# Conformer convolution block with residual layer norm and routed top-2 experts

A Trainium2 kernel in raw Bass, and a series of changes to it. Each change is traced through the code, then its result is given.

The kernel runs a gated pointwise convolution, a 31-tap depthwise convolution, a second pointwise projection and a layer norm. It then routes 256 tokens to two of 32 experts each and normalises the sum. Weights stream by DMA through the slots of `ring`; GpSimd, ScalarE and VectorE form high and low parts, taps and statistics, and the tensor engine does matmuls and transposes in the eight banks of `ps`. Experts are taken four at a time by `quad`: rows are gathered with `pick`, passed through gate, up and down products, and the result `y` is combined through `pickT` into `ps_add` and added to `h`. Every engine has its own instruction stream, and counting semaphores such as `add_ps`, `added`, `y_sb` and `rows_sum_in` order producers and consumers.

## The inputs

The reference program's inputs, by name, type and shape:

~~~text
x: float32 [1, 256, 2048]
meta_tokens: float32 [16, 2048]
ln_mix_g: float32 [1, 2048]
ln_mix_b: float32 [1, 2048]
ln_ffn_g: float32 [1, 2048]
ln_ffn_b: float32 [1, 2048]
conv_pw1_w: float32 [1, 2048, 4096]
conv_pw1_b: float32 [1, 4096]
conv_dw_w: float32 [1, 31, 2048]
conv_dw_b: float32 [1, 2048]
conv_ln_g: float32 [1, 2048]
conv_ln_b: float32 [1, 2048]
conv_pw2_w: float32 [1, 2048, 2048]
conv_pw2_b: float32 [1, 2048]
mla_wdq: float32 [0, 2048, 512]
mla_q_norm_g: float32 [0, 512]
mla_wuq: float32 [0, 512, 3072]
mla_wdkv: float32 [0, 2048, 320]
mla_kv_norm_g: float32 [0, 256]
mla_wukv: float32 [0, 256, 4096]
mla_wo: float32 [0, 2048, 2048]
hgrn_w_in: float32 [0, 2048, 8192]
hgrn_lb_logits: float32 [1, 2048]
hgrn_norm_g: float32 [0, 128]
hgrn_wo: float32 [0, 2048, 2048]
router_w: float32 [2048, 32]
router_b: float32 [32]
moe_w_gate: float32 [1, 32, 2048, 512]
moe_w_up: float32 [1, 32, 2048, 512]
moe_w_down: float32 [1, 32, 512, 2048]
~~~

## The kernel

This version passes the check below. Parts that the changes do not touch are left out, as marked.

~~~python
import concourse.bass as bass
from concourse import mybir
from concourse.bass import ds
from contextlib import ExitStack
D = 2048
SEQ = 256
META = 16
LEN = META + SEQ
TAPS = 31
E = 32
GROUPS = 4
PER = E // GROUPS
FF = 512
P = 128
KT = D // P
TT = SEQ // P
SLOTS = 64
BLOCKS = SEQ // SLOTS
ALPHA = 2.0 ** 0.25
LN_EPS = 1e-5
PAD = TAPS - 1 - META
PAR = 5 + TAPS
RING = 12
RAW = 4
PARTS = 4
W1_CHUNKS = 2 * KT
W_CHUNKS = W1_CHUNKS + KT
QUAD = 4
QUADS = E // QUAD
PW2_LEAD = 2
MID_QUAD = 4
N_CONSTS = 9
BEGUN = 2
SUMMED = 4
DVE_TAPS = TAPS - BEGUN - SUMMED
AHEAD = 8
WARM = 22
AFTER_LOGITS = 12
TERMS = 17
PAIR_OF = (0, 1, 2, 1)
TILE_OPS = DVE_TAPS + 3
SHIFT_TILES = KT - 2
SHIFTED = ((0, 4), (4, 8), (8, 12), (12, 14))
SQUARED = ((0, 4), (4, 8), (14, 15), (8, 12), (12, 14), (15, 16))
NORMED = ((0, 1), (1, 2), (2, 4), (4, 8), (8, 12), (12, 16))
def build(nc, xT_in, x_in, par_in, w1, w2, b2, ln1_g, ln1_b, ln2_g, ln2_b, rw_in, rb_in, wg, wu, wd, out):
    f32, bf16, u32, i32 = mybir.dt.float32, mybir.dt.bfloat16, mybir.dt.uint32, mybir.dt.int32
    f32r = mybir.dt.float32r
    ALU, ACT, AX = mybir.AluOpType, mybir.ActivationFunctionType, mybir.AxisListType
    ctx = ExitStack()
    with ctx:
        def sb(name, shape, dt=f32):
            return ctx.enter_context(nc.sbuf_tensor(name, shape, dt))
        def sem(name):
            return ctx.enter_context(nc.semaphore(name))
        def under(name, shape):
            with nc.sbuf_tensor(name, shape, f32r) as tensor:
                return tensor
        with nc.sbuf_tensor("ring_r", [P, RING, 2048], f32r) as ring_r, \
                nc.sbuf_tensor("xT_r", [P, KT, LEN], f32r) as xT_r:
# ... lines 61 to 130 left out
        def by_k(t, g):
            return h[:, t, g * 1024:(g + 1) * 1024].rearrange("p (n c) -> p c n", c=8)
# ... lines 133 to 140 left out
        ps = ctx.enter_context(nc.psum_tensor("ps", [P, 8, 512], f32))
        def running(j):
            bank = 7 - j % 2
            return ps[:, bank, 0:SEQ], ps[:, bank, SEQ:2 * SEQ]
        def products_of(j):
            return terms[:, SUMMED * (j % 2):SUMMED * (j % 2) + SUMMED, :]
# ... lines 147 to 158 left out
        SCALED_BANK = (6, 7, 3, 4)
        ROWS_BANK = (6, 4)
# ... lines 161 to 187 left out
        centred = sem("centred")
        squared = sem("squared")
        var_in = sem("var_in")
        root = sem("root")
        var_ready = sem("var_ready")
        root_made = sem("root_made")
        pool_steps = sem("pool_steps")
        scaled = sem("scaled")
        silu_c = sem("silu_c")
        pw2 = sem("pw2")
        step = sem("step")
        cols_s = sem("cols_in")
        rows_sum_in, sums_ps, sums_sb = sem("rows_sum_in"), sem("sums_ps"), sem("sums_sb")
        raw_sb = sem("raw_sb")
        rows_ps = sem("rows_ps")
        normed = sem("normed")
        hT_ps = sem("hT_ps")
        hT_sb = sem("hT_sb")
        h_hi_s, h_lo_s = sem("h_hi"), sem("h_lo")
        logits_T = sem("logits_T")
        logits = sem("logits")
        logit_sb = sem("logit_sb")
        logit_sum = sem("logit_sum")
        scores_s = sem("scores")
        routed_s = sem("routed_s")
# ... lines 213 to 236 left out
        def wait(eng, s, value):
            if isinstance(value, int) and value <= 0:
                return
            eng.wait_ge(s, value)
        w1_v = w1.rearrange("(k p) n -> p k n", p=P)
        DVE_LOWS = (1,)
        def low_made(eng, n):
            if isinstance(n, int) and n <= max(DVE_LOWS):
                if n in DVE_LOWS:
                    eng.wait_ge(w_lo_dve, DVE_LOWS.index(n) + 1)
                else:
                    eng.wait_ge(w_lo, n + 1 - sum(m < n for m in DVE_LOWS))
            else:
                eng.wait_ge(w_lo, n + 1 - len(DVE_LOWS))
        def raw_slot(n):
            return n % RAW
        def hi_slot(n):
            return RAW + 2 * (n % PARTS)
        def lo_slot(n):
            return RAW + 2 * (n % PARTS) + 1
# ... lines 257 to 259 left out
        LOADS = [("gate", 0, 0), ("up", 0, 2), ("gate", 1, 4), ("up", 1, 6), ("down", 0, 8), ("down", 1, 10)]
        def landed_before(s):
            return W_CHUNKS // RAW if s < RAW else 0
        def chunk_used(eng, s, items):
            if not (isinstance(items, int) and items <= 0):
                eng.wait_ge(freed[s], items)
        def last_use(kind, s):
            return s // 4 * 4 + 3 if kind != "down" else s + 1
        def in_halves(n):
            return isinstance(n, int) and n == 1
        def normed_in(k):
            return [a <= k < b for a, b in NORMED].index(True)
        def in_advance(n):
            return isinstance(n, int) and n == 2
        def n_is_first(n):
            return isinstance(n, int) and n == 0
        UP_END, DOWN_END = 7, 11
        def expert_of(m):
            return m % E
        def block_of(m):
            return m // E
        def load_quads(eng):
            eng.wait_ge(pairs_s, 1)
            return eng.value_load(quads_i[0:1, 0:1], min_val=QUADS, max_val=BLOCKS * QUADS)
        def load_last(eng):
            return eng.value_load(quads_i[0:1, 1:2], min_val=QUADS - 1, max_val=BLOCKS * QUADS - 1)
        def load_late(eng):
            return eng.value_load(quads_i[0:1, 3:4], min_val=MID_QUAD, max_val=(BLOCKS - 1) * QUADS + MID_QUAD)
        def load_late_adds(eng):
            return eng.value_load(quads_i[0:1, 4:5], min_val=16 * MID_QUAD - 8,
                                  max_val=16 * ((BLOCKS - 1) * QUADS + MID_QUAD) - 8)
        def load_last_adds(eng):
            return eng.value_load(quads_i[0:1, 2:3], min_val=16 * (QUADS - 1) - 8, max_val=16 * (BLOCKS * QUADS - 1) - 8)
        @block.sync
        def _(sp):
# ... lines 295 to 305 left out
            def pw2_chunk(k):
                n = W1_CHUNKS + k
                low_made(sp, n - RAW)
                sp.dma_start(ring[:, raw_slot(n), :], w2[k * P:(k + 1) * P, :]).then_inc(arrived[raw_slot(n)], 16)
            xT_v = xT_in.rearrange("(k p) t -> p k t", p=P)
            pw1_chunks(0, xT_v)
            sp.dma_start(b2_cols[:, :], b2.rearrange("o (p k) -> (o p) k", k=KT)).then_inc(b2_s, 16)
            sp.dma_start(rw[:, :], rw_in).then_inc(rw_s, 16)
            sp.dma_start(rb[:, :], rb_in.broadcast_to([P, E])).then_inc(rb_s, 16)
            for dst, src in ((gain_cols, ln1_g), (bias_cols, ln1_b)):
                sp.dma_start(dst[:, :], src.rearrange("o (k p) -> p (o k)", p=P),
                             allow_slow_non_contiguous=True).then_inc(cols_s, 16)
            for dst, src in ((gain_k, ln1_g), (bias_k, ln1_b)):
                sp.dma_start(dst[:, :].rearrange("p (g c) -> p g c", g=2),
# ... lines 320 to 330 left out
            for k in range(RAW, KT):
                pw2_chunk(k)
            def expert_chunks(n, e, q, ends=False):
                for kind, a, s in LOADS:
                    if ends and kind == "down":
# ... lines 336 to 375 left out
            def quad(i):
                for q in range(QUAD):
                    expert_chunks(QUAD * i + q, expert_of(QUAD * i + q), q)
# ... lines 379 to 389 left out
            for q in range(QUAD):
                expert_chunks(QUAD * last + q, E - QUAD + q, q, ends=(q == QUAD - 1))
            sp.wait_ge(freed[UP_END], QUAD * last + QUAD)
            sp.dma_start(gain, ln2_g.broadcast_to([P, D])).then_inc(gain2_s, 16)
            sp.dma_start(bias, ln2_b.broadcast_to([P, D])).then_inc(bias2_s, 16)
            for t, c in ((1, 0), (1, 1), (1, 2), (0, 0), (1, 3), (0, 1), (0, 2), (0, 3)):
                cols = slice(c * 512, (c + 1) * 512)
# ... lines 397 to 400 left out
        def _(pool):
            n_marks = [0]
            def mark(ins):
                n_marks[0] += 1
                ins.then_inc(marks, 1)
                pool.wait_ge(marks, n_marks[0])
            def const(ins):
                ins.then_inc(consts, 1)
# ... lines 409 to 426 left out
            def low(n, c):
                pool.wait_ge(w_hi, n + 1)
                nc.gpsimd.tensor_tensor(ring_r[:, lo_slot(c), :], ring[:, raw_slot(c), :],
                                        ring_r[:, hi_slot(c), :].bitcast(f32), ALU.subtract).then_inc(w_lo, 1)
            def pool_sum(tile, j):
# ... lines 432 to 437 left out
                nc.gpsimd.tensor_tensor(part[:, 0, :], part[:, 0, :], part[:, 1, :], ALU.add
                                        ).then_inc(pool_steps if last else pooled, 1)
                if last:
                    pool.wait_ge(pool_steps, KT + 1)
                    nc.gpsimd.tensor_tensor(part[:, 0, :], part[:, 0, :], shift, ALU.subtract).then_inc(pooled, 1)
            def low_pass(i, tiles=4):
                for j in range(tiles):
                    low(8 * i + 2 * j + PARTS, 2 * j % 4)
                    low(8 * i + 2 * j + 1 + PARTS, (2 * j + 1) % 4)
                    pool_sum(4 * i + j, j)
            def shift_tiles(a, b):
                pool.wait_ge(kept, b)
                pool.wait_ge(shifted, 1)
                part = conv[:, a:b, :]
                nc.gpsimd.tensor_tensor(part, part, shift.rearrange("p (o t) -> p o t", o=1)
                                        .broadcast_to([P, b - a, SEQ]), ALU.subtract).then_inc(centred, 1)
            def inverse_root(count, dst, var):
                pool.wait_ge(var_ready, count)
                nc.gpsimd.tensor_tensor(dst, var, minus_half[:, 0:dst.shape[1]], ALU.pow).then_inc(root_made, 1)
            for n in range(PARTS):
                if n not in DVE_LOWS:
# ... lines 459 to 486 left out
        def _(act):
            def preload(func):
                act.preload_act_table(func)
            def high(n, c):
                act.wait_ge(arrived[raw_slot(c)], 16 * (n - c) // RAW + 16 * (c // RAW) + 16)
                wait(act, w_used, n - PARTS + 1)
                nc.scalar.activation(ring_r[:, hi_slot(c), :], ring[:, raw_slot(c), :], ACT.Copy
                                     ).then_inc(w_hi, 1)
# ... lines 495 to 508 left out
                    def gate():
                        act.wait_ge(w_used, 2 * tile + 2)
                        wait(act, made, tile - 1)
                        nc.scalar.activation(glu_sig[:, j % 2, :], ps[:, 2 * PAIR_OF[j] + 1, 0:LEN], ACT.Sigmoid,
                                             bias=par[:, ds(at + 1, 1)]).then_inc(glu_s, 1)
# ... lines 514 to 541 left out
            def keep_before(i, j):
                tile = 4 * i + j - 1
                act.wait_ge(taps, tile * TILE_OPS + TILE_OPS)
                nc.scalar.activation(conv[:, ds(tile, 1), :].rearrange("p o t -> p (o t)"),
                                     running((j + 3) % 4)[1], ACT.Copy).then_inc(kept, 1)
# ... lines 547 to 589 left out
            act.wait_ge(logits, 1)
            nc.scalar.activation(logit_parts[:, 0:P], ps[:, 0, 0:P], ACT.Copy).then_inc(logit_sb, 1)
            def high_rows(n):
                t, g = n % 2, n // 2
                act.wait_ge(normed, t + 1)
                nc.scalar.activation(h_hi[:, t, 8 * g:8 * g + 8, :], by_k(t, g), ACT.Copy).then_inc(h_hi_s, 1)
# ... lines 596 to 602 left out
            def copy_x(i):
                chunk_used(act, UP_END, QUAD * i)
                for b in range(8):
# ... lines 606 to 610 left out
                    ins.then_inc(x_sb, 1)
            def quad(i, ends=False):
                for q in range(QUAD):
                    n = QUAD * i + q
# ... lines 615 to 621 left out
                    chunk_used(act, DOWN_END, n + 1)
                    wait(act, add_ps, 8 * (2 * i + q // 2))
                    half = slice(q % 2 * SLOTS, (q % 2 + 1) * SLOTS)
                    nc.scalar.activation(y[half, 0:1024], ps_y[0:SLOTS, :, :].rearrange("p b n -> p (b n)"), ACT.Copy
                                         ).then_inc(y_sb[0], 1)
            act.wait_ge(cols_s, 64)
            copy_x(0)
# ... lines 629 to 639 left out
            quad(last, ends=True)
            act.wait_ge(add_ps, 16 * last + 8)
            for c in range(4):
                act.wait_ge(end_ps, c + 1)
# ... lines 644 to 659 left out
        def _(dve):
            n_step, n_root = [0], [0]
            def done(ins):
                n_step[0] += 1
                ins.then_inc(step, 1)
                dve.wait_ge(step, n_step[0])
            def inverse_root(root, var, tmp):
                tmp = tmp[:, 0:1]
                n_root[0] += 1
                dve.wait_ge(root_made, n_root[0])
                refine(root, var, tmp)
# ... lines 671 to 690 left out
            def make_u(tile):
                j = tile % 4
                dve.wait_ge(glu_s, tile + 1)
                nc.vector.scalar_tensor_tensor(
                    out=u[:, tile % 2, PAD:PAD + LEN], in0=ps[:, 2 * PAIR_OF[j], 0:LEN],
                    scalar=par[:, tile * PAR:tile * PAR + 1], in1=glu_sig[:, tile % 2, :],
                    op0=ALU.add, op1=ALU.mult).then_inc(made, 1)
            def conv_tile(tile):
                at = tile * PAR
# ... lines 700 to 703 left out
                for k in range(DVE_TAPS):
# ... lines 705 to 709 left out
                    nc.vector.scalar_tensor_tensor(out=dst, in0=u[:, tile % 2, k:k + SEQ],
                                                   scalar=par[:, at + 5 + k:at + 6 + k], in1=dst,
                                                   op0=ALU.mult, op1=ALU.add).then_inc(taps, 1)
                rest = products_of(tile)[:, 0, :]
                dve.wait_ge(pooled, tile + 1)
# ... lines 715 to 722 left out
                if tile >= SHIFT_TILES:
                    dve.wait_ge(shifted, 1)
                    nc.vector.tensor_tensor(conv[:, tile, :], sums_ab[1], shift, ALU.subtract).then_inc(taps, 1)
                elif tile == 0:
                    nc.vector.tensor_copy(total_c, sums_ab[1]).then_inc(taps, 1)
                else:
                    nc.vector.tensor_tensor(total_c, sums_ab[1], total_c, ALU.add).then_inc(taps, 1)
            make_u(0)
            for tile in range(KT):
                conv_tile(tile)
                if tile == 4:
                    dve.wait_ge(b2_hi, 1)
                    nc.vector.tensor_tensor(b2_parts[:, 1, :], b2_cols[:, :], b2_parts[:, 0, :].bitcast(f32),
                                            ALU.subtract).then_inc(b2_lo, 1)
                    dve.wait_ge(rw_s, 16)
                    dve.wait_ge(cols_s, 64)
                    rw_k = rw[:, :].rearrange("p (k e) -> p k e", e=E)
                    for cols, dst in ((bias_cols, bias_rw.rearrange("p (k e) -> p k e", e=E)), (gain_cols, rw_k)):
                        nc.vector.tensor_tensor(dst, rw_k, cols[:, :].rearrange("p (k o) -> p k o", o=1)
                                                .broadcast_to([P, KT, E]), ALU.mult).then_inc(rows_sum_in, 1)
            def over_tiles(row, a, b):
                return row.rearrange("p (o t) -> p o t", o=1).broadcast_to([P, b - a, SEQ])
            def centre_tiles(c):
                a, b = NORMED[c]
                dve.wait_ge(centred, 4)
                part = conv[:, a:b, :]
                done(nc.vector.tensor_tensor(part, part, over_tiles(mean_sb, a, b), ALU.subtract))
            def scale_tiles(c):
                a, b = NORMED[c]
                part = conv[:, a:b, :]
                nc.vector.tensor_tensor(part, part, over_tiles(rstd_c, a, b), ALU.mult).then_inc(scaled, 1)
            def split_tiles(c):
                a, b = NORMED[c]
                dve.wait_ge(silu_c, b)
                nc.vector.tensor_copy(s_hi[:, a:b, :], conv[:, a:b, :]).then_inc(s_hi_s, 1)
                dve.wait_ge(s_hi_s, c + 1)
                nc.vector.tensor_tensor(s_lo[:, a:b, :], conv[:, a:b, :], s_hi[:, a:b, :].bitcast(f32),
                                        ALU.subtract).then_inc(s_lo_s, 1)
# ... lines 761 to 764 left out
            nc.vector.scalar_tensor_tensor(out=var_c, in0=ps_var, scalar=LN_EPS, in1=newton,
                                           op0=ALU.add, op1=ALU.subtract).then_inc(var_in, 1)
            dve.wait_ge(sums_ps, 1)
            nc.vector.tensor_copy(row_sums[:, :, :].rearrange("p a e -> p (a e)"), ps_sums).then_inc(sums_sb, 1)
            for c in range(2):
                centre_tiles(c)
# ... lines 771 to 781 left out
            def norm_stats(t):
                for c in range(4):
                    dve.wait_ge(raw_sb, 4 * t + c + 1)
                    ins = nc.vector.bn_stats(stats[:, t, c, :], h[:, t, c * 512:(c + 1) * 512])
                done(ins)
                done(nc.vector.bn_aggr(mv[:, t, :], stats[:, t, :, :].rearrange("p c s -> p (c s)")))
                nc.vector.tensor_scalar(mv[:, t, 1:2], mv[:, t, 1:2], LN_EPS, None, ALU.add).then_inc(var_ready, 1)
            def logit_offset(t):
                inverse_root(rstd[:, t:t + 1], mv[:, t, 1:2], norm_tmp)
                done(nc.vector.tensor_scalar(offset[:, t, :], row_sums[:, 1, :], mv[:, t, 0:1], rstd[:, t:t + 1],
                                             ALU.mult, ALU.mult))
                done(nc.vector.tensor_tensor(offset[:, t, :], row_sums[:, 0, :], offset[:, t, :], ALU.subtract))
            def normalise(t):
                dve.wait_ge(hT_ps, 2 + 2 * t)
                nc.vector.tensor_scalar(h[:, t, :], h[:, t, :], mv[:, t, 0:1], rstd[:, t:t + 1],
                                        ALU.subtract, ALU.mult).then_inc(normed, 1)
            dve.wait_ge(sums_sb, 1)
            norm_stats(0)
# ... lines 800 to 804 left out
            dve.wait_ge(logits, 2)
            nc.vector.tensor_copy(logit_parts[:, P:2 * P], ps[:, 1, 0:P]).then_inc(logit_sb, 1)
            dve.wait_ge(logits_T, 1)
            done(nc.vector.tensor_reduce(ps_raw, ps[:, 2, 0:SEQ].rearrange("p (t g e) -> p t e g", t=TT, g=4),
# ... lines 809 to 855 left out
            def pick_slots(i, rank=rank):
                wait(dve, x_ps, 8 * i)
                wait(dve, weighted, i)
                nc.vector.tensor_tensor(
# ... lines 860 to 862 left out
                    rank[:, :, ds(expert_of(QUAD * i), QUAD)].rearrange("p t (i o) -> p t i o", o=1)
                    .broadcast_to([P, TT, QUAD, SLOTS]), ALU.is_equal).then_inc(picked_s, 1)
            pick_slots(0, rank=ps_rank0)
            done(nc.vector.tensor_copy(rank[:, :, :], ps_rank0))
# ... lines 867 to 880 left out
            for k in range(2):
                for t in range(TT):
                    nc.vector.tensor_tensor_reduce(out=picked[:, :], in0=score[:, t, :], in1=hot[:, k, t, :],
                                                   scale=1.0, scalar=0.0, op0=ALU.mult, op1=ALU.add,
                                                   accum_out=gates[:, k, t:t + 1]).then_inc(step, 1)
                    n_step[0] += 1
                    dve.wait_ge(step, n_step[0])
            done(nc.vector.tensor_tensor(gsum[:, :], gates[:, 0, :], gates[:, 1, :], ALU.add))
            done(nc.vector.reciprocal(gsum[:, :], gsum[:, :]))
            for k in range(2):
                ins = nc.vector.tensor_tensor(gates[:, k, :], gates[:, k, :], gsum[:, :], ALU.mult)
            done(ins)
            for t in range(TT):
                done(nc.vector.tensor_scalar(weight[:, t, :], hot[:, 0, t, :], gates[:, 0, t:t + 1], None, ALU.mult))
                done(nc.vector.scalar_tensor_tensor(out=weight[:, t, :], in0=hot[:, 1, t, :],
                                                    scalar=gates[:, 1, t:t + 1], in1=weight[:, t, :],
                                                    op0=ALU.mult, op1=ALU.add))
            def add_rows(adds, banks):
                for k in banks:
                    dve.wait_ge(add_ps, adds + k + 1)
                    part = h[:, k // 4, k % 4 * 512:(k % 4 + 1) * 512]
                    nc.vector.tensor_tensor(part, part, ps_add[:, k % 2, :], ALU.add).then_inc(added, 1)
            def quad(i, ends=False, adds=None):
                if adds is None:
                    adds = 16 * i - 8 if not ends else last_adds
                dve.wait_ge(picked_s, i + 1)
                wait(dve, pT_ps, 2 * i)
                nc.vector.tensor_tensor(
                    pick_w[:, :, :, :], pick[:, :, :, :].bitcast(f32),
                    weight[:, :, ds(expert_of(QUAD * i), QUAD)].rearrange("p t (i o) -> p t i o", o=1)
                    .broadcast_to([P, TT, QUAD, SLOTS]), ALU.mult).then_inc(weighted, 1)
                if not ends:
                    pick_slots(i + 1)
                if isinstance(i, int):
                    dve.wait_ge(h_lo_s, 4)
                for q in range(QUAD):
                    n = QUAD * i + q
                    pair = 2 * i + q // 2
                    combines = q % 2 == 0 and not (q == 0 and isinstance(i, int))
                    dve.wait_ge(act_done, n + 1)
                    wait(dve, midT_ps, n)
                    up = 256 - q % 2 * 256
                    nc.vector.tensor_tensor(mid, act_sb, ps_gu[:, up:up + 256], ALU.mult).then_inc(mid_done, 1)
                    if combines:
                        add_rows((adds, 16 * i)[q // 2], range(0, 4))
                    dve.wait_ge(midT_ps, n + 1)
                    chunk_used(dve, DOWN_END, n)
                    nc.vector.tensor_copy(midT, ps_mid.rearrange("p (c s) -> p c s", c=2)).then_inc(midT_sb, 1)
                    if combines:
                        add_rows((adds, 16 * i)[q // 2], range(4, 8))
                    if q % 2 == 1:
                        dve.wait_ge(pT_ps, pair + 1)
                        wait(dve, add_ps, 8 * pair)
                        nc.vector.tensor_copy(pickT[:, :, :], ps_pT.rearrange("p (t c) -> p t c", t=TT)
                                              ).then_inc(pT_sb, 1)
                    if q == QUAD - 1 and ends:
                        break
                    if isinstance(i, int) and q < 2:
                        dve.wait_ge(rows_ps, q + 1)
                        part = h[:, :, q * 1024:(q + 1) * 1024]
                        gain_1, bias_1 = (ps[:, bank:bank + 2, :].rearrange("p (o b) n -> p o (b n)", o=1)
                                          .broadcast_to([P, TT, 1024]) for bank in ROWS_BANK)
                        nc.vector.scalar_tensor_tensor(out=part, in0=part, scalar=ALPHA, in1=gain_1,
                                                       op0=ALU.mult, op1=ALU.mult).then_inc(total_0, 1)
                        dve.wait_ge(total_0, 2 * q + 1)
                        nc.vector.scalar_tensor_tensor(out=part, in0=bias_1, scalar=ALPHA, in1=part,
                                                       op0=ALU.mult, op1=ALU.add).then_inc(total_0, 1)
                        dve.wait_ge(total_0, 2 * q + 2)
                    chunk_used(dve, DOWN_END, n + 1)
                    wait(dve, add_ps, 8 * pair)
                    nc.vector.tensor_copy(y[q % 2 * SLOTS:(q % 2 + 1) * SLOTS, 1024:2048],
                                          ps_y[SLOTS:P, :, :].rearrange("p b n -> p (b n)")).then_inc(y_sb[1], 1)
            quad(0)
            quads = load_quads(dve)
# ... lines 955 to 963 left out
            with dve.Fori(0, QUADS - 1 - MID_QUAD) as i:
                quad(late + i, adds=late_adds + 16 * i)
            quad(last, ends=True)
            adds = 16 * last + 8
            def end_rows(c):
                dve.wait_ge(end_ps, c + 1)
                nc.vector.tensor_copy(y[SLOTS:P, c * 512 + 256:(c + 1) * 512], ps_y[SLOTS:P, c % 2, 0:256]
                                      ).then_inc(end_y[1], 1)
            def end_add(c):
                cols = slice(c * 512, (c + 1) * 512)
                for t in range(TT):
                    dve.wait_ge(add_ps, adds + 2 * c + t + 1)
                    if c < 3:
                        nc.vector.tensor_tensor(h[:, t, cols], h[:, t, cols], ps_add[:, t, :], ALU.add
                                                ).then_inc(added, 1)
                for t in range(TT):
                    if c < 3:
                        dve.wait_ge(added, adds + 2 * c + t + 1)
                    ins = nc.vector.bn_stats(stats[:, t, c, :], h[:, t, cols] if c < 3 else ps_end[:, t, :])
                return ins
            end_rows(0)
            end_rows(1)
            end_add(0)
            end_rows(2)
            end_add(1)
            end_rows(3)
            end_add(2)
            done(end_add(3))
            for t in range(TT):
                ins = nc.vector.bn_aggr(mv[:, t, :], stats[:, t, :, :].rearrange("p c s -> p (c s)"))
            done(ins)
            nc.vector.tensor_scalar(mv[:, :, 1], mv[:, :, 1], LN_EPS, None, ALU.add).then_inc(var_ready, 1)
            def centre(t, c):
                cols = slice(c * 512, (c + 1) * 512)
                src, by = (h[:, t, cols], ps_gain[:, c, :]) if c < 3 else (ps_end[:, t, :], gain[:, cols])
                return nc.vector.scalar_tensor_tensor(
                    out=ps[:, SCALED_BANK[c], :] if t == 0 else result[:, 1, cols], in0=src,
                    scalar=mv[:, t, 0:1], in1=by, op0=ALU.subtract, op1=ALU.mult)
# ... lines 1002 to 1012 left out
            for c in range(5):
                if c < 4:
                    centre(0, c).then_inc(centred_0, 1)
                if c > 0:
                    cols = slice((c - 1) * 512, c * 512)
                    dve.wait_ge(centred_0, c)
                    nc.vector.scalar_tensor_tensor(out=result[:, 0, cols], in0=ps[:, SCALED_BANK[c - 1], :],
                                                   scalar=rstd[:, 0:1], in1=bias[:, cols],
                                                   op0=ALU.mult, op1=ALU.add).then_inc(out_dve, 1)
        @block.tensor
        def _(pe):
# ... lines 1024 to 1059 left out
            def prime_bias(bank):
                nc.tensor.matmul(ps[:, bank, :], ones_r[:, :], b2_rows[:, bank % 4 * 512:(bank % 4 + 1) * 512],
                                 start=True, stop=False)
            def prime_x(bank):
                return nc.tensor.matmul(ps[:, bank, :], ident_alpha[:, :],
                                        h[:, bank // 4, bank % 4 * 512:(bank % 4 + 1) * 512], start=False, stop=False)
            def squares_part(c):
                pe.wait_ge(squared, c + 1)
                for k in range(*SQUARED[c]):
                    mm = nc.tensor.matmul(ps_var, mean_w[:, :], squares[:, k, :], start=(k == 0),
                                          stop=(k == KT - 1))
                return mm
            def mean_part(k):
                pe.wait_ge(taps, k * TILE_OPS + DVE_TAPS + (3 if k < KT - 1 else 2))
                return nc.tensor.matmul(ps_mean, mean_w[:, :], conv[:, k, :], start=(k == SHIFT_TILES),
                                        stop=(k == KT - 1))
            pe.wait_ge(consts, N_CONSTS)
            pe.wait_ge(made, KT - 1)
            pe.wait_ge(taps, SHIFT_TILES * TILE_OPS)
            nc.tensor.matmul(ps_shift, mean_w[:, :], total_c, start=True, stop=True).then_inc(shift_ps, 1)
            pe.wait_ge(b2_rows_s, 32)
            pe.wait_ge(made, KT)
            for bank in range(4):
                prime_bias(bank)
            pe.wait_ge(rows_sum_in, 2)
            pe.wait_ge(shifted, 1)
            for a, part in enumerate((bias_rw, rw[:, :])):
                for k in range(KT):
                    mm = nc.tensor.matmul(ps_sums[:, a * E:(a + 1) * E], ones[:, :], part[:, k * E:(k + 1) * E],
                                          start=(k == 0), stop=(k == KT - 1))
            mm.then_inc(sums_ps, 1)
            for c in range(2):
                squares_part(c)
            pe.wait_ge(x_s, 16)
            for bank in range(2):
                prime_x(bank)
            pe.wait_ge(shifted, 1)
            mean_part(KT - 2)
            for c in range(2, 5):
                squares_part(c)
            prime_x(2)
            mean_part(KT - 1).then_inc(sums, 1)
            squares_part(5).then_inc(sums, 1)
# ... lines 1103 to 1137 left out
            def keep_clock(count):
                for _ in range(count):
                    mm = nc.tensor.matmul(ps[:, 3, 0:P], ones[:, :], ones[:, :], start=True, stop=True)
                return mm
# ... lines 1142 to 1144 left out
                        pe.wait_ge(raw_sb, 4 * t + k // 4 + 1)
                    mm = nc.tensor.transpose(ps[:, 4 * t + k // 4, (k % 4) * P:(k % 4 + 1) * P],
                                             h[:, t, k * P:(k + 1) * P], ident[:, :])
                    if k % 8 == 7:
                        mm.then_inc(hT_ps, 1)
            for t in range(TT):
                pe.wait_ge(hT_sb, 2 + 2 * t)
                for k in range(KT):
                    cg = k % 4
                    mm = nc.tensor.matmul(ps[cg * E:(cg + 1) * E, t, 0:P], rw[:, k * E:(k + 1) * E],
                                          hT[:, k, t * P:(t + 1) * P], start=(k < 4), stop=(k >= KT - 4))
                mm.then_inc(logits, 1)
            pe.wait_ge(logit_sb, TT)
            for t in range(TT):
                mm = nc.tensor.transpose(ps[:, 2, t * P:(t + 1) * P], logit_parts[:, t * P:(t + 1) * P], ident[:, :])
            mm.then_inc(logits_T, 1)
            keep_clock(AFTER_LOGITS).then_inc(first_used, 1)
            pe.wait_ge(routed_s, 1)
            nc.tensor.matmul(ps[:, 2, 0:E], before[:, :], routed[:, 0, :], start=True, stop=True)
            nc.tensor.matmul(ps[:, 2, E:2 * E], ones_b[:, :], routed[:, 0, :], start=True, stop=False)
            nc.tensor.matmul(ps[:, 2, E:2 * E], before[:, :], routed[:, 1, :], start=False, stop=True)
            nc.tensor.matmul(ps[:, 3, 0:E], ones_b[:, :], routed[:, 0, :], start=True, stop=False)
            nc.tensor.matmul(ps[:, 3, 0:E], ones_b[:, :], routed[:, 1, :], start=False, stop=True
                             ).then_inc(ranks_ps, 1)
            def gather(i, banks):
                pe.wait_ge(picked_s, i + 1)
                for b in banks:
                    wait(pe, x_sb, 8 * i + b - 1)
                    for kk in range(2):
                        for at, (part, t) in enumerate(((h_hi, 0), (h_hi, 1), (h_lo, 0), (h_lo, 1))):
                            mm = nc.tensor.matmul(ps_x[:, b % 2, kk * 256:(kk + 1) * 256],
                                                  part[:, t, 2 * b + kk, :],
                                                  pick[:, t, :, :].rearrange("p i s -> p (i s)"),
                                                  start=(at == 0), stop=(at == 3))
                    mm.then_inc(x_ps, 1)
            def rows_part(half):
                wait(pe, total_0, 2 * half)
                for bank, cols in zip(ROWS_BANK, (gain_cols, bias_cols)):
                    for k in range(8):
                        at = 8 * half + k
                        mm = nc.tensor.matmul(ps[:, bank + k // 4, k % 4 * P:(k % 4 + 1) * P],
                                              cols[:, at:at + 1].broadcast_to([P, P]), ident[:, :],
                                              start=True, stop=True)
                mm.then_inc(rows_ps, 1)
            def landed(s, n):
                pe.wait_ge(arrived[s], 16 * (landed_before(s) + n) + 16)
            def combine(rows, pairs, adds, banks):
                pe.wait_ge(y_sb[0], rows)
                pe.wait_ge(y_sb[1], rows)
                pe.wait_ge(pT_sb, pairs)
                for k in banks:
                    t, cb = k // 4, k % 4
                    wait(pe, added, adds + max(k - 1, 0))
                    nc.tensor.matmul(ps_add[:, k % 2, :], pickT[:, t, :], y[:, cb * 512:(cb + 1) * 512],
                                     start=True, stop=True).then_inc(add_ps, 1)
            def prime_end(adds):
                pe.wait_ge(added, adds)
                for t in range(TT):
                    nc.tensor.matmul(ps_end[:, t, :], ident[:, :], h[:, t, 3 * 512:4 * 512], start=True, stop=False)
            def end_down(c, n):
                s = 8 + c
                landed(s, n if c % 2 == 0 else 0)
                if c < 2:
                    pe.wait_ge(y_sb[0], n)
                    pe.wait_ge(y_sb[1], n)
                else:
                    pe.wait_ge(end_y[0], c - 1)
                    pe.wait_ge(end_y[1], c - 1)
                for f in range(4):
                    for g in range(2):
                        mm = nc.tensor.matmul(ps_y[g * SLOTS:(g + 1) * SLOTS, c % 2, 0:256],
                                              midT[:, f % 2, (f // 2) * SLOTS:(f // 2 + 1) * SLOTS],
                                              ring[:, s, f * 512 + g * 256:f * 512 + (g + 1) * 256],
                                              start=(f == 0), stop=(f == 3))
                mm.then_inc(end_ps, 1)
            def end_combine(c, adds):
                pe.wait_ge(end_y[0], c + 1)
                pe.wait_ge(end_y[1], c + 1)
                for t in range(TT):
                    if c < 3:
                        pe.wait_ge(added, adds + 2 * max(c - 1, 0) + (t + 1 if c else 0))
                    nc.tensor.matmul(ps_add[:, t, :] if c < 3 else ps_end[:, t, :], pickT[:, t, :],
                                     y[:, c * 512:(c + 1) * 512], start=(c < 3), stop=True).then_inc(add_ps, 1)
            def quad(i, ends=False, adds=None):
                if adds is None:
                    adds = 16 * i - 8 if not ends else last_adds
                for q in range(QUAD):
                    n = QUAD * i + q
                    pair = 2 * i + q // 2
                    combines = q % 2 == 0 and not (q == 0 and isinstance(i, int))
                    if q == QUAD - 1 and ends:
                        prime_end(16 * last + 8)
                    wait(pe, act_done, n)
                    wait(pe, mid_done, n)
                    for m in range(4):
                        g, half = m // 2, m % 2
                        s = 4 * g + half
                        odd = g == 0 and q % 2 == 1
                        pair_of = slice(s + 2, RING + s + 1, RING - 2) if odd else slice(s, s + 3, 2)
                        if in_halves(n) and half == 1:
                            if g == 1:
                                landed(s, 0)
                            landed(s + 2, 0)
                        elif in_advance(n) and m == 1:
                            landed(1, 0)
                        else:
# ... lines 1251 to 1264 left out
                        if m == 1:
                            mm.then_inc(first_used, 1)
                        elif half == 1 or n_is_first(n):
                            mm.then_inc(freed[s + 2], 1)
                        if n_is_first(n) and m < 2:
                            if m == 0:
                                pe.wait_ge(h_lo_s, 4)
                            gather(0, range(4 + 2 * m, 6 + 2 * m))
                    if isinstance(i, int) and q < 2:
                        if q == 0:
                            pe.wait_ge(x_sb, 8)
                            pe.wait_ge(weighted, 1)
                        rows_part(q)
                    if isinstance(i, int) and q == 2:
                        pe.wait_ge(total_0, 4)
                    if combines:
                        combine(n, pair, (adds, 16 * i)[q // 2], range(0, 4))
                    if q % 2 == 1:
                        pe.wait_ge(weighted, i + 1)
                        wait(pe, pT_sb, pair)
                        for t in range(TT):
                            mm = nc.tensor.transpose(ps_pT[:, t * P:(t + 1) * P],
                                                     pick_w[:, t, q - 1:q + 1, :].rearrange("p i s -> p (i s)"),
                                                     ident[:, :])
                        mm.then_inc(pT_ps, 1)
                    if q == QUAD - 1 and not ends:
                        gather(i + 1, range(0, 4))
                    pe.wait_ge(mid_done, n + 1)
                    wait(pe, midT_sb, n)
                    for c in range(2):
                        src = mid[:, c * P:(c + 1) * P] if ends and q == QUAD - 1 else mid[:, c::2]
                        mm = nc.tensor.transpose(ps_mid[:, c * P:(c + 1) * P], src, ident[:, :])
                    mm.then_inc(midT_ps, 1)
                    if combines:
                        combine(n, pair, (adds, 16 * i)[q // 2], range(4, 8))
                    if q == QUAD - 1 and not ends:
                        gather(i + 1, range(4, 8))
                    pe.wait_ge(midT_sb, n + 1)
                    if q == QUAD - 1 and ends:
                        pe.wait_ge(pT_sb, pair + 1)
                        end_down(0, n)
                        for c in range(1, 4):
                            end_down(c, n)
                            end_combine(c - 1, 16 * last + 8)
                        end_combine(3, 16 * last + 8)
                        break
                    wait(pe, y_sb[0], n)
                    wait(pe, y_sb[1], n)
                    for f in range(4):
                        s = 8 + f
                        landed(8 + f // 2 * 2, n)
                        for nb in range(2):
                            for g in range(2):
                                mm = nc.tensor.matmul(ps_y[g * SLOTS:(g + 1) * SLOTS, nb, :],
                                                      midT[:, f % 2, (f // 2) * SLOTS:(f // 2 + 1) * SLOTS],
                                                      ring[:, s, g * 1024 + nb * 512:g * 1024 + (nb + 1) * 512],
                                                      start=(f == 0), stop=(f == 3))
# ... lines 1322 to 1339 left out
def kernel(**inputs):
# ... lines 1341 to 1359 left out
    args = [nc.dram_tensor(n, a.shape, _mybir.dt.from_np(a.dtype), kind="ExternalInput").ap()
            for n, a in arrays.items()]
    out = nc.dram_tensor("out", (SEQ, D), _mybir.dt.float32, kind="ExternalOutput").ap()
# ... lines 1363 to 1366 left out
~~~

## The check

Each version is built for the chip and then run in the instruction-level simulator with its race detector on. The run must end, and the outputs must be finite and agree with the reference within bounds. A version can fail by a data race (a PSUM bank conflict among them), a semaphore race, a deadlock, NaN or inf, wrong values, a read of memory that it has not written, or a refusal by the build. The simulator fills memory that was never written with NaN and refuses most reads of bytes that still belong to an earlier tile.

## Change 1, to the kernel above

~~~diff
--- before.py
+++ after.py
@@ -35,7 +35,7 @@
 DVE_TAPS = TAPS - BEGUN - SUMMED
 AHEAD = 8
 WARM = 22
-AFTER_LOGITS = 12
+AFTER_LOGITS = 24
 TERMS = 17
 PAIR_OF = (0, 1, 2, 1)
 TILE_OPS = DVE_TAPS + 3
@@ -197,6 +197,7 @@
         pw2 = sem("pw2")
         step = sem("step")
         cols_s = sem("cols_in")
+        scaled_rw = sem("scaled_rw")
         rows_sum_in, sums_ps, sums_sb = sem("rows_sum_in"), sem("sums_ps"), sem("sums_sb")
         raw_sb = sem("raw_sb")
         rows_ps = sem("rows_ps")
@@ -739,7 +740,11 @@
                     rw_k = rw[:, :].rearrange("p (k e) -> p k e", e=E)
                     for cols, dst in ((bias_cols, bias_rw.rearrange("p (k e) -> p k e", e=E)), (gain_cols, rw_k)):
                         nc.vector.tensor_tensor(dst, rw_k, cols[:, :].rearrange("p (k o) -> p k o", o=1)
-                                                .broadcast_to([P, KT, E]), ALU.mult).then_inc(rows_sum_in, 1)
+                                                .broadcast_to([P, KT, E]), ALU.mult).then_inc(scaled_rw, 1)
+                    dve.wait_ge(scaled_rw, 2)
+                    for a, part in enumerate((bias_rw, rw[:, :])):
+                        nc.vector.tensor_reduce(row_sums[:, a, :], part.rearrange("p (k e) -> p e k", e=E), AX.X,
+                                                ALU.add).then_inc(rows_sum_in, 1)
             def over_tiles(row, a, b):
                 return row.rearrange("p (o t) -> p o t", o=1).broadcast_to([P, b - a, SEQ])
             def centre_tiles(c):
@@ -895,8 +900,10 @@
                 done(nc.vector.scalar_tensor_tensor(out=weight[:, t, :], in0=hot[:, 1, t, :],
                                                     scalar=gates[:, 1, t:t + 1], in1=weight[:, t, :],
                                                     op0=ALU.mult, op1=ALU.add))
-            def add_rows(adds, banks):
+            def add_rows(adds, banks, skip_last=False):
                 for k in banks:
+                    if skip_last and k % 4 == 3:
+                        continue
                     dve.wait_ge(add_ps, adds + k + 1)
                     part = h[:, k // 4, k % 4 * 512:(k % 4 + 1) * 512]
                     nc.vector.tensor_tensor(part, part, ps_add[:, k % 2, :], ALU.add).then_inc(added, 1)
@@ -922,12 +929,12 @@
                     up = 256 - q % 2 * 256
                     nc.vector.tensor_tensor(mid, act_sb, ps_gu[:, up:up + 256], ALU.mult).then_inc(mid_done, 1)
                     if combines:
-                        add_rows((adds, 16 * i)[q // 2], range(0, 4))
+                        add_rows((adds, 16 * i)[q // 2], range(0, 4), skip_last=ends and q == 2)
                     dve.wait_ge(midT_ps, n + 1)
                     chunk_used(dve, DOWN_END, n)
                     nc.vector.tensor_copy(midT, ps_mid.rearrange("p (c s) -> p c s", c=2)).then_inc(midT_sb, 1)
                     if combines:
-                        add_rows((adds, 16 * i)[q // 2], range(4, 8))
+                        add_rows((adds, 16 * i)[q // 2], range(4, 8), skip_last=ends and q == 2)
                     if q % 2 == 1:
                         dve.wait_ge(pT_ps, pair + 1)
                         wait(dve, add_ps, 8 * pair)
@@ -978,7 +985,7 @@
                                                 ).then_inc(added, 1)
                 for t in range(TT):
                     if c < 3:
-                        dve.wait_ge(added, adds + 2 * c + t + 1)
+                        dve.wait_ge(added, adds - 2 + 2 * c + t + 1)
                     ins = nc.vector.bn_stats(stats[:, t, c, :], h[:, t, cols] if c < 3 else ps_end[:, t, :])
                 return ins
             end_rows(0)
@@ -1197,6 +1204,19 @@
                     wait(pe, added, adds + max(k - 1, 0))
                     nc.tensor.matmul(ps_add[:, k % 2, :], pickT[:, t, :], y[:, cb * 512:(cb + 1) * 512],
                                      start=True, stop=True).then_inc(add_ps, 1)
+            def combine_last(rows, pairs, adds, banks):
+                pe.wait_ge(y_sb[0], rows)
+                pe.wait_ge(y_sb[1], rows)
+                pe.wait_ge(pT_sb, pairs)
+                for k in banks:
+                    t, cb = k // 4, k % 4
+                    if cb == 3:
+                        dst = ps_end[:, t, :]
+                    else:
+                        dst = ps_add[:, k % 2, :]
+                        pe.wait_ge(added, adds + (0, 0, 1, 1, 3, 3, 4)[k])
+                    nc.tensor.matmul(dst, pickT[:, t, :], y[:, cb * 512:(cb + 1) * 512],
+                                     start=(cb < 3), stop=(cb < 3)).then_inc(add_ps, 1)
             def prime_end(adds):
                 pe.wait_ge(added, adds)
                 for t in range(TT):
@@ -1232,8 +1252,10 @@
                     n = QUAD * i + q
                     pair = 2 * i + q // 2
                     combines = q % 2 == 0 and not (q == 0 and isinstance(i, int))
-                    if q == QUAD - 1 and ends:
-                        prime_end(16 * last + 8)
+                    early = ends and q == 2
+                    if early:
+                        prime_end(16 * last)
+                        combine_last(n, pair, 16 * i, range(0, 2))
                     wait(pe, act_done, n)
                     wait(pe, mid_done, n)
                     for m in range(4):
@@ -1277,7 +1299,9 @@
                         rows_part(q)
                     if isinstance(i, int) and q == 2:
                         pe.wait_ge(total_0, 4)
-                    if combines:
+                    if early:
+                        combine_last(n, pair, 16 * i, range(2, 4))
+                    elif combines:
                         combine(n, pair, (adds, 16 * i)[q // 2], range(0, 4))
                     if q % 2 == 1:
                         pe.wait_ge(weighted, i + 1)
@@ -1295,7 +1319,9 @@
                         src = mid[:, c * P:(c + 1) * P] if ends and q == QUAD - 1 else mid[:, c::2]
                         mm = nc.tensor.transpose(ps_mid[:, c * P:(c + 1) * P], src, ident[:, :])
                     mm.then_inc(midT_ps, 1)
-                    if combines:
+                    if early:
+                        combine_last(n, pair, 16 * i, range(4, 8))
+                    elif combines:
                         combine(n, pair, (adds, 16 * i)[q // 2], range(4, 8))
                     if q == QUAD - 1 and not ends:
                         gather(i + 1, range(4, 8))
@@ -1305,8 +1331,8 @@
                         end_down(0, n)
                         for c in range(1, 4):
                             end_down(c, n)
-                            end_combine(c - 1, 16 * last + 8)
-                        end_combine(3, 16 * last + 8)
+                            end_combine(c - 1, 16 * last + 6)
+                        end_combine(3, 16 * last + 6)
                         break
                     wait(pe, y_sb[0], n)
                     wait(pe, y_sb[1], n)
~~~

The change adds `scaled_rw` and per-partition reductions into `row_sums`, doubles `AFTER_LOGITS`, and in the last quad primes `ps_end` earlier, sending the column-3 products of `combine_last` there. Two things are to be checked: whether every shifted `added` threshold matches the adds `add_rows` and `end_add` issue, and whether `ps_end` is free when primed and accumulates undisturbed until `end_combine`.

In the last quad, `add_rows` at `q == 0` brings `added` to 16·last. At `q == 2`, `skip_last` passes over banks 3 and 7, so six adds follow. In `combine_last`, banks 2, 4 and 6 rewrite `ps_add[:, 0, :]` after 1, 3 and 4 adds, which cover banks 0, 2 and 4. Bank 5 waits for 3, past bank 1's add. `end_combine` counts from `16 * last + 6`, and `adds - 2 + 2 * c + t + 1` is that base plus 2c + t + 1. `add_ps` still gains eight. The thresholds match. On the `rw` side, `rows_sum_in` still reaches 2, now by the two reductions, which follow the wait for both scalings.

`prime_end(16 * last)` reads column 3 of `h` after its last add there. The wait also lies behind `act_done` for the quad's first expert, and `not ends` bars further gathers. The rest of `q == 2` works on `ps_gu`, `ps_mid`, `ps_add` and `ps_y`, which `q == 3` already used beside a live `ps_end` in the kernel above. Priming has `start=True`; later products have `start=False`, and the Trainium skill's PSUM page says such matmuls add where the bit is set. The sum survives to `end_combine(3)`.

Verdict: it passes the check.

Result: the version passed the check.

## Change 2, on top of change 1

~~~diff
--- before.py
+++ after.py
@@ -1090,11 +1090,8 @@
                 prime_bias(bank)
             pe.wait_ge(rows_sum_in, 2)
             pe.wait_ge(shifted, 1)
-            for a, part in enumerate((bias_rw, rw[:, :])):
-                for k in range(KT):
-                    mm = nc.tensor.matmul(ps_sums[:, a * E:(a + 1) * E], ones[:, :], part[:, k * E:(k + 1) * E],
-                                          start=(k == 0), stop=(k == KT - 1))
-            mm.then_inc(sums_ps, 1)
+            nc.tensor.matmul(ps_sums, ones[:, :], row_sums[:, :, :].rearrange("p a e -> p (a e)"),
+                             start=True, stop=True).then_inc(sums_ps, 1)
             for c in range(2):
                 squares_part(c)
             pe.wait_ge(x_s, 16)
@@ -1299,9 +1296,7 @@
                         rows_part(q)
                     if isinstance(i, int) and q == 2:
                         pe.wait_ge(total_0, 4)
-                    if early:
-                        combine_last(n, pair, 16 * i, range(2, 4))
-                    elif combines:
+                    if combines:
                         combine(n, pair, (adds, 16 * i)[q // 2], range(0, 4))
                     if q % 2 == 1:
                         pe.wait_ge(weighted, i + 1)
~~~

The change computes `ps_sums` with one matmul over `row_sums`, and at the last quad's `q == 2` runs `combine` over banks 0 to 3 in place of `combine_last` over banks 2 and 3. Two things are to be checked: whether `row_sums` holds both finished reductions when that matmul reads it, and whether `add_ps`, `added` and `ps_add` stay in step between `combine` and `add_rows`.

Each `tensor_reduce` fills one half of `row_sums` and adds 1 to `rows_sum_in`, after `dve.wait_ge(scaled_rw, 2)`. The matmul stands behind `pe.wait_ge(rows_sum_in, 2)`, so both halves are finished when it reads them.

At the last quad's `q == 2`, `combine_last(n, pair, 16 * i, range(0, 2))` still writes banks 0 and 1 and takes `add_ps` to 16·last + 2. After the gate and up products, `combine` begins again at bank 0. Its wait is for `added` at 16·last, already met at `prime_end`. VectorE's bank 0 add reads `ps_add[:, 0, :]` once `add_ps` is 16·last + 1, a count the first product reached. Nothing in those two waits orders that read against the second matmul into `ps_add[:, 0, :]`.

The Trainium skill's PSUM page states that two engines on one bank and quadrant collide without arbitration. A second fault follows: bank 3's product now lands in `ps_add[:, 1, :]`, while `skip_last` still drops bank 3's add. That product is issued three matmuls later, so the collision is met first.

Verdict: it fails with a data race.

Result: the version failed with a data race.

~~~text
PsumBankConflict: PSUM bank conflict (core 0): DVE READ(ps) and the earlier PE WRITE(ps) both use PSUM bank 6, partitions 0-31, and nothing orders them: the earlier instruction is PE instruction #4296 and engine DVE is only synchronized with PE instructions through #4295. Two engines may not access one 2048-byte PSUM bank within the same 32-partition quadrant at the same time, reads included and whether or not their bytes overlap (here partitions 0-127 on PE and 0-127 on DVE): the bank is one single-ported RAM per partition and the hardware does not arbitrate. On trn2 the NEFF runs to completion and NRT reports TRAINIUM_NC_ERROR_TYPE_PSUM_COLLISION (NRT_EXEC_COMPLETED_WITH_ERR, code 1004), a colliding read can return corrupted data and a colliding Activation or DVE write is mostly dropped; measured for every pairing of a PE write, an Activation read or write and a DVE read or write in one block, clean across quadrants and across banks. Order the two with a semaphore wait, or put them on different banks. (neuron-cc's scheduler fences such pairs, in a pass concourse does not run; Tile serializes the accesses to each PSUM bank.)
[cut]
~~~

## Change 3, on top of change 1

~~~diff
--- before.py
+++ after.py
@@ -1090,11 +1090,8 @@
                 prime_bias(bank)
             pe.wait_ge(rows_sum_in, 2)
             pe.wait_ge(shifted, 1)
-            for a, part in enumerate((bias_rw, rw[:, :])):
-                for k in range(KT):
-                    mm = nc.tensor.matmul(ps_sums[:, a * E:(a + 1) * E], ones[:, :], part[:, k * E:(k + 1) * E],
-                                          start=(k == 0), stop=(k == KT - 1))
-            mm.then_inc(sums_ps, 1)
+            nc.tensor.matmul(ps_sums, ones[:, :], row_sums[:, :, :].rearrange("p a e -> p (a e)"),
+                             start=True, stop=True).then_inc(sums_ps, 1)
             for c in range(2):
                 squares_part(c)
             pe.wait_ge(x_s, 16)
~~~

The change replaces the tensor engine's loop of matmuls over `bias_rw` and `rw` with one matmul of `ones` and `row_sums` into `ps_sums`. Two things are to be checked: whether `rows_sum_in` at 2 means that both halves of `row_sums` hold their per-partition sums, and whether the later copy of `ps_sums` into `row_sums` is ordered after the matmul's read.

VectorE scales `rw_k` into `bias_rw` and `rw`, then stops at `dve.wait_ge(scaled_rw, 2)`. Two `tensor_reduce` instructions follow: the first sums `bias_rw` over `k` into `row_sums[:, 0, :]`, the second sums `rw` into `row_sums[:, 1, :]`. Each adds 1 to `rows_sum_in` when it completes, so `pe.wait_ge(rows_sum_in, 2)` needs both. The matmul of `ones` with the 64 columns adds over the 128 partitions. The removed loop added over partitions and over 16 values of `k`; the latter sum is now already in `row_sums`. Half `a` lands in columns `a * E:(a + 1) * E`, as the loop placed it.

The matmul reads `row_sums` and raises `sums_ps` by 1 on completion. In the lines printed, VectorE writes `row_sums` again only in the `tensor_copy` from `ps_sums`, which stands behind `dve.wait_ge(sums_ps, 1)`. The overwrite therefore follows the matmul's read, and the copy's read of `ps_sums` follows its write. That copy raises `sums_sb`, and `dve.wait_ge(sums_sb, 1)` precedes `norm_stats(0)`.

Verdict: it passes the check.

Result: the version passed the check.

## Change 4, on top of change 3

~~~diff
--- before.py
+++ after.py
@@ -35,7 +35,7 @@
 DVE_TAPS = TAPS - BEGUN - SUMMED
 AHEAD = 8
 WARM = 22
-AFTER_LOGITS = 24
+AFTER_LOGITS = 12
 TERMS = 17
 PAIR_OF = (0, 1, 2, 1)
 TILE_OPS = DVE_TAPS + 3
@@ -985,7 +985,7 @@
                                                 ).then_inc(added, 1)
                 for t in range(TT):
                     if c < 3:
-                        dve.wait_ge(added, adds - 2 + 2 * c + t + 1)
+                        dve.wait_ge(added, adds + 2 * c + t + 1)
                     ins = nc.vector.bn_stats(stats[:, t, c, :], h[:, t, cols] if c < 3 else ps_end[:, t, :])
                 return ins
             end_rows(0)
~~~

The change sets `AFTER_LOGITS` back to 12 and raises by two the `added` count that `end_add` waits for before `bn_stats`. Two things are to be checked: whether `added` can reach `adds + 2 * c + t + 1` from the adds issued before that wait, and whether `first_used` is still raised once, by the last `keep_clock` matmul.

`add_rows` brings `added` to 16·last by the end of the last quad's `q == 0`. At `q == 2`, `skip_last` drops banks 3 and 7, so six adds bring it to 16·last + 6. `end_add(0)` issues two more, one for each `t`, and the count stands at 16·last + 8. Its first `bn_stats`, with `c = 0` and `t = 0`, now waits for `adds + 1`, and `adds = 16 * last + 8`, so it needs 16·last + 9.

The increments of `added` are on VectorE's own instructions in `add_rows` and `end_add`. The next one belongs to `end_add(1)`, which comes after `end_rows(2)` in the same strict FIFO queue, behind the stuck `bn_stats`. The tensor engine cannot break the circle: `end_combine(2)` waits for `end_y[1]` at 3, but `end_rows(0)` and `end_rows(1)` gave only 2, and `end_rows(2)` is stuck too.

`keep_clock(AFTER_LOGITS)` returns its last `mm`, so `first_used` gets one increment with 12 matmuls or 24. That place holds; the wait on `added` never ends.

Verdict: it deadlocks.

Result: the version deadlocked.

~~~text
DeadlockException: Deadlock detected!
simulate(): machine quiescent with 10 timeline(s) still parked — deadlock:
  Core 0: DVE waits for an instruction of its own.
  The program has branches, so an instruction said to be still to come may never run.
  Core 0: DVE is stuck at I-3929 (BNStats, kernel.py:989): added (Sem197) is 120 and must be >= 121. DVE I-3937 (TensorTensor, kernel.py:984) would add 1, but comes 4 instructions after this wait, on the same engine; 3 more instructions would add to it.
  Core 0: PL is stuck at I-849 (TensorTensor, kernel.py:457): var_ready (Sem163) is 2 and must be >= 3. DVE I-3972 (TensorScalarPtr, kernel.py:1002) would add 1, but comes 22 instructions after I-3929, where DVE is stuck.
[cut]
~~~
